# A change to a kernel

A Trainium2 kernel in raw Bass. Each change is traced through the code before it is run; then its result is given, and at the end why.

## The inputs

From the reference program:

~~~python
D_MODEL = 1024
BATCH = 1
SEQ = 256
DEPTH = 1
D_MIX = D_MODEL
D_MLSTM = D_MIX // 2
D_DIFF = D_MIX - D_MLSTM
ML_HEADS = 4
ML_HD = D_MLSTM // ML_HEADS
CONV_W = 4
CHUNK = 128
DA_HEADS = 4
DA_VD = D_DIFF // DA_HEADS
DA_QD = DA_VD // 2
Q_BLOCK = 128
REL_BUCKETS = 32
REL_MAX_DIST = 128
N_GROUPS = 4
EXP_PER_GROUP = 8
N_EXPERTS = N_GROUPS * EXP_PER_GROUP
TOP_K_FINE = 2
D_FF_EXP = 512
EPS = 1e-6
SUBLN_EPS = 1e-5
IN_COLS = 3 * D_MLSTM + 3 * D_DIFF
DEPTH_2 = 2
SSD_D_INNER = D_MODEL
SSD_HEADDIM = 64
SSD_HEADS = SSD_D_INNER // SSD_HEADDIM
SSD_GROUPS = 2
SSD_HPG = SSD_HEADS // SSD_GROUPS
SSD_STATE = 128
SSD_CONV = 4
SSD_CHUNK = 128
SSD_CONV_DIM = SSD_D_INNER + 2 * SSD_GROUPS * SSD_STATE
RET_HEADS = 4
RET_QK_DIM = 128
RET_HEAD_V = D_MODEL // RET_HEADS
RET_CHUNK = 128
ROPE_BASE = 10000.0
ATT_Q_HEADS = 16
ATT_KV_HEADS = 2
ATT_GROUP = ATT_Q_HEADS // ATT_KV_HEADS
ATT_HEAD_DIM = D_MODEL // ATT_Q_HEADS
WINDOW = 128
ATT_BLOCK = 128
N_BRANCH = 3
D_FF = 2816
def setup_inputs(seed=0):
    out = dict(first_inputs(seed))
    for name, value in second_inputs(seed + 1).items():
        if name != "x":
            out[name + "_2"] = value
    return out
def setup_inputs(seed=0):
    import zlib
    import numpy as np
    out = dict(_drawn_inputs(seed))
    spreads = {}
    factors = {'b_rg': 2.87, 'attn_sinks_2': 6.082}
    for name, (base, spread) in spreads.items():
        noise = np.random.default_rng([zlib.crc32(name.encode()), seed]).standard_normal(out[name].shape)
        drawn = base * np.exp(spread * noise) if base else spread * noise
        out[name] = __import__('jax').numpy.asarray(drawn.astype(out[name].dtype))
    for name, factor in factors.items():
        out[name] = (out[name] * factor).astype(out[name].dtype)
    return out
~~~

## The kernel

This version passes the check below. Parts that the changes do not touch are left out, as marked.

~~~python
from contextlib import ExitStack, contextmanager
import math
import concourse.bass as bass
import numpy as np
from concourse import mybir
P = 128
T = 256
TT = T // P
D = 1024
KT = D // P
UNIT = 2048
SLOTS = 6
BANKS = 8
NEG = -1e30
H1 = 4
EXPERTS = 32
GROUPS = 4
PER_GROUP = 8
FE = 512
CAP = 32
PASSES = T // CAP
QUAD = 4
QUADS = EXPERTS // QUAD
LAM_INIT = 0.8 - 0.6 * math.exp(-0.3 * 0)
EPS = 1e-6
SUBLN_EPS = 1e-5
LAYERS = 2
FF = 2816
FT = FF // P
SSD_H = 16
SSD_G = 2
CONV_T = 12
DT_ROWS = 48
RET_H = 4
ATT_H = 16
ATT_D = 64
ALU = mybir.AluOpType
ACT = mybir.ActivationFunctionType
AX = mybir.AxisListType
F32 = mybir.dt.float32
F32R = mybir.dt.float32r
I32 = mybir.dt.int32
AHEAD_UNITS = 2
END_AHEAD = AHEAD_UNITS + 1
HI_BUFFERS = AHEAD_UNITS + 1
FFN_HI_BUFFERS = HI_BUFFERS + 1
# ... lines 47 to 53 stand in the diff
GATE_TILE = 64
FIRST = [("g2", KT), ("convw", 16), ("convb", 4), ("mnorm", 4), ("mskip", 4), ("wgate", 12 * GATE_ROWS),
         ("bi", 1), ("bf", 1), ("lam", 256), ("danorm", 1), ("wroute", KT * 36), ("broute", 36),
         ("wmq", 512), ("wmk", 512), ("bias", 4 * (P + T))]
SECOND = [("decay", RET_H * 3 * P), ("cos", TT * 64), ("sin", TT * 64), ("bias", ATT_H * 2 * P)]
LAYER = [("gpre1", KT), ("gmix", KT), ("gpre2", KT), ("convw", CONV_T * 4), ("convb", CONV_T), ("wdt", KT * 16),
         ("gssd", KT), ("gret", KT), ("bgate", 3 * KT), ("dtbias", 1), ("alog", 1), ("dskip", KT), ("sinks", ATT_H)]
def offsets(table):
    out, at = {}, 0
    for name, n in table:
        out[name] = (at, n)
        at += n
    return out, at
def place(jobs, banks):
    where, uses = {}, [0] * banks
    for i, name in enumerate(jobs):
        if name is None:
            continue
        b = i % banks
        assert name not in where, name
        where[name] = (b, uses[b])
        uses[b] += 1
    return where, uses
FIRST_JOBS = ([f"n1.{i}" for i in range(4)]
              + ["c.0", "c.1", "v.0", "v.1", "qd.0"]
              + [f"mq.{i}" for i in range(2)] + [f"mk.{i}" for i in range(2)]
              + ["qd.1", "gates", "kd.0"] + [f"vtok.{t}" for t in range(2)]
              + ["kd.1", "gcol", "bc.0", "bc.1"]
              + [f"ds0.{c}" for c in range(2)] + [f"ds1.{hp}.{c}" for hp in range(2) for c in range(2)]
              + [f"ms.{h}" for h in range(4)]
              + [f"vdtok.{t}" for t in range(2)] + ["num.0", "num.1", "den", "daT.0", "daT.1", "daT.2"]
              + ["z.0", "dout.0", "dout.1", "z.1", "hT.0", "hT.1", None, None, "ydT.0", "ydT.1"]
              + [f"out.{n}.{t}" for n in range(2) for t in range(2)]
              + [f"n2.{i}" for i in range(4)] + ["route", "rank"])
PROJECTIONS = [f"{s}.{i}" for s in ("c", "v", "qd", "kd", "vd", "z") for i in range(2)]
OUT_SPLIT = [f"out.{n}.{u}" for u in range(2) for n in range(2)]
FIRST_SPLIT = PROJECTIONS[1:] + OUT_SPLIT
VD_UNITS = {"vd.0": None, "vd.1": "vdtok.1"}
FIRST_UNITS = ([(name, VD_UNITS.get(name, name)) for name in PROJECTIONS] + [(name, name if name.endswith(".1") else None) for name in OUT_SPLIT])
HIGH_HOME = dict(zip(FIRST_SPLIT, "MDLMDLMLMPLMPRM"))
FIRST_ORDER = {
    "act": [("n1.ss", 2), ("x_hi", 1), ("unit_hi", 2), ("lam_exp", 1), ("unit_hi", 3), ("cact", 1),
            ("unit_hi", 2), ("softplus", 1), ("unit_hi", 2), ("em", 1), ("me", 8), ("ds_exp", 16),
            ("unit_hi", 3), ("h_sq", 1), ("d_sq", 1), ("unit_hi", 1), ("y_hi", 2),
            ("unit_hi", 1), ("y_hi", 1), ("unit_hi", 1), ("n2.ss", 1), ("xcols_act", 2), ("n2.ss", 1), ("lg_exp", 2), ("le_exp", 1)],
    "dve": [("pad", 1), ("one", 2), ("n1.xn", 2), ("x_lo", 1), ("unit_lo", 1), ("lam_dots", 2), ("wroute", 1), ("unit_lo", 1), ("conv", 2),
            ("unit_lo", 1), ("conv", 2), ("unit_lo", 4),
            ("irow", 1), ("absf", 1), ("minf", 1), ("skip", 4), ("rows", 2), ("unit_lo", 1),
            ("ds_max", 3), ("unit_lo", 1), ("da", 1), ("unit_lo", 1), ("da", 1), ("unit_lo", 1), ("h_centred", 1), ("unit_lo", 1), ("h_var", 1), ("hn", 1),
            ("d_var", 1), ("ym", 1), ("y_lo", 1), ("unit_lo", 1), ("dn", 1), ("ym", 1), ("y_lo", 1), ("unit_lo", 1), ("y_lo", 1), ("unit_lo", 1),
            ("xcols", 2), ("n2.xn", 1),
            ("chosen", 1), ("lg_max", 1), ("n2.xn", 1), ("passes", 1), ("le_diff", 1)],
    "pool": [("n1.rstd", 2), ("h_rstd", 1), ("d_rstd", 1), ("n2.rstd", 2)],
# ... lines 107 to 113 stand in the diff
def is_wide(name, b, i):
    return (b, i) in WIDE["gb".index(name)]
def end_jobs(name, b, i):
    return [f"{name}.{b}.{i}.{n}" for n in "ab"] if is_wide(name, b, i) else [f"{name}.{b}.{i}"]
def fillers(n):
    return [None] * (-n % BANKS)
LAYER_JOBS = ([f"f1.n.{i}" for i in range(4)] + with_skips(ffn_in_jobs("f1"))
              + [f"f1.out.{n}.{t}" for n in range(2) for t in range(2)]
              + [f"mx.n.{i}" for i in range(4)]
              + [f"rq.{t}" for t in range(2)] + [f"rk.{t}" for t in range(2)]
              + [f"rv.{n}.{t}" for n in range(2) for t in range(2)]
              + [f"rg.{n}.{t}" for n in range(2) for t in range(2)]
              + [f"xbc.{i}" for i in range(6)]
              + [f"rqT.{i}" for i in range(2)] + [f"rkT.{i}" for i in range(2)]
              + ["dt"] + [f"z.{i}" for i in range(4)] + [f"rs.{h}" for h in range(4)]
              + ["dtcol", "cb.0", "cb.1"] + [f"xst.{i}" for i in range(4)]
              + [f"ro.{t}.{i}" for t in range(2) for i in range(2)]
              + [f"sbc.{i}" for i in range(4)] + [f"aq.{i}" for i in range(3)] + ["sy.0", "sy.1"]
              + [f"sbc.{i}" for i in range(4, 8)] + ["akv", "aq.3", "g.0.0", "sy.2", "sy.3"] + [f"rT.{i}" for i in range(4)] + ["avT"]
              + [f"as.0.{kv}.{i}" for i in range(2) for kv in range(2)] + ["g.0.1"]
              + [f"as.1.{kv}.{i}" for i in range(3) for kv in range(2)]
              + ["g.0.2"] + [f"as.1.{kv}.3" for kv in range(2)] + ["g.0.3"]
              + ["b.0.0", "ssum"] + [f"b.0.{i}" for i in range(1, 4)]
              + [f"ap.0.{kv}.{j}" for kv in range(2) for j in range(2)] + ["g.1.0", "ao.0.0", "ao.0.1"]
              + [f"ap.1.{kv}.{j}.{s}" for kv in range(2) for j in range(2) for s in range(2)] + ["g.1.1", "ao.1.0", "ao.1.1"]
              + [job for m in (1, 2) for a in ("g", "b") for i in range(4) if (a, m, i // 2) != ("g", 1, 0)
# ... lines 140 to 146 stand in the diff
END_SPLIT = ([f"{a}.{b}.{i}" for b in (1, 2) for a in ("g", "b") for i in range(4)]
             + [f"mx.out.{n}.{i}" for n in range(2) for i in range(2)])
END_HOME = [(6, None, 4, 5)[j % 4] for j in range(14)] + [4, 3, 5, 6, None, 4]
END_READ = (["b.0.1", "b.0.2", "ap.1.1.1.1", "ap.1.1.1.1"] + END_SPLIT[:10]
            + ["g.2.2", "g.2.3", "g.2.3", "b.2.0", "b.2.1", "b.2.2"])
MID_SPLIT = (("z.0", "zT", "xbc.3"), ("z.1", "ro", "rkT.1"), ("z.2", "columns", "dt"), ("z.3", "xdt", "xbc.4"),
             ("aq.0", "columns", "z.2"), ("aq.1", "rT", "rs.3"), ("aq.2", "columns", "aq.0"), ("akv", "rT", "aq.1"),
             ("aq.3", "columns", "aq.2"), ("g.0.0", "rT", "akv"), ("g.0.1", "columns", "aq.3"), ("g.0.2", "sw", "sy.3"),
             ("g.0.3", "columns", "g.0.1"), ("b.0.0", "sw", "g.0.2"), ("b.0.1", "aq", "as.1.1.3"), ("b.0.2", "columns", "g.0.3"),
             ("b.0.3", "sw", "b.0.0"))
MID_NAMES = [name for name, _, _ in MID_SPLIT]
FFN_SPLITS = FT + FT // 2 - WHOLE_UNITS
SPLIT_BEFORE = {"f1": 0, "mx": FFN_SPLITS, "mid": FFN_SPLITS + len(MIX_SPLIT),
                "end": FFN_SPLITS + len(MIX_SPLIT) + len(MID_SPLIT),
                "f2": FFN_SPLITS + len(MIX_SPLIT) + len(MID_SPLIT) + len(END_SPLIT)}
SPLITS = SPLIT_BEFORE["f2"] + FFN_SPLITS
def row_units(name, jobs):
    return [(f"{name}.0", None), (f"{name}.1", jobs)]
def ffn_units(f):
    return ([(f"{f}.in.{i}", f"{f}.in.{i}" if i < WHOLE_UNITS else f"{f}.in.{i}.b") for i in range(FT)]
            + [(f"{f}.out.{i}", None if i < FT // 2 - 1 else f"{f}.out.1.1") for i in range(FT // 2)])
LAYER_UNITS = (ffn_units("f1") + row_units("rq", "rq.1") + row_units("rk", "rk.1")
               + [u for r in ("rv", "rg") for n in range(2) for u in row_units(f"{r}.{n}", f"{r}.{n}.1")]
               + [(f"xbc.{i}", f"xbc.{i}") for i in range(6)] + [(f"z.{i}", f"z.{i}") for i in range(4)]
               + [(f"aq.{i}", f"aq.{i}") for i in range(3)] + [("akv", "akv"), ("aq.3", "aq.3")]
               + [(f"{a}.{m}.{i}", end_jobs(a, m, i)[-1]) for m in range(3) for a in ("g", "b") for i in range(4)]
               + [u for n in range(2) for u in row_units(f"mx.out.{n}", f"mx.out.{n}.1")]
               + ffn_units("f2"))
LAYER_PARTS = sum(end is None for _, end in LAYER_UNITS)
TWICE = 15
LAYER_SLOTS = [i % SLOTS if i < TWICE else 0 if i == TWICE else (i - 1) % SLOTS for i in range(len(LAYER_UNITS))]
FIRST_SLOTS = [i % SLOTS for i in range(len(FIRST_UNITS))]
class Banks:
    def __init__(self, full_sems, free_sems, jobs, base, l=None):
        self.full_sems, self.free_sems, self.base, self.l = full_sems, free_sems, base, l
        self.where, self.uses = place(jobs, BANKS)
    def bank(self, job):
        return self.where[job][0]
    def count(self, job, extra):
        b, use = self.where[job]
        n = self.base[b] + use + extra
        return n if self.l is None else self.l * self.uses[b] + n
    def full(self, job):
        return self.full_sems[self.bank(job)]
    def free(self, job):
        return self.free_sems[self.bank(job)]
# ... lines 193 to 196 left out
    def claim(self, pe, job):
        b, use = self.where[job]
        if self.base[b] + use:
            pe.wait_ge(self.free(job), self.count(job, 0))
# ... lines 201 to 205 left out
class Units:
    def __init__(self, landed_sems, parts_sem, units, slots, base, parts_base, B, l=None):
        self.landed_sems, self.parts_sem, self.base, self.B, self.l = landed_sems, parts_sem, base, B, l
        self.parts_base, self.slots = parts_base, slots
        self.names = [n for n, _ in units]
        self.ends = dict(units)
# ... lines 212 to 240 left out
        self.make, self.prefix, self.per, self.l, self.before = make, prefix, per, l, before
# ... lines 242 to 249 left out
    def at(self, name, k=1):
        self.asked[name] = max(k, self.asked.get(name, 0))
        n = k + self.before.get(name, 0)
        assert n > 0, name
        return self.sem(name), (n if self.l is None else self.l * self.per.get(name, 1) + n)
# ... lines 255 to 275 left out
    def at(self, name, k=1):
        engine, counts = self.where[name]
        return self.sems[engine], counts[k - 1]
# ... lines 279 to 297 left out
        self.area, self.at, self.high = area, 0, 0
# ... lines 299 to 337 left out
def project_columns(pe, B, U, ps, ring, job, unit, moving, ready=None):
# ... lines 339 to 348 left out
def project_rows(pe, B, U, ps, ring, jobs, units, held):
    for u, unit in enumerate(units):
        pe.wait_ge(*U.landed(unit))
        w = ring[U.slot(unit)].rearrange("p (k n) -> p k n", k=KT // 2)
        for t in range(TT):
            if u == 0:
                B.claim(pe, jobs[t])
            for k in range(KT // 2):
                kk = u * (KT // 2) + k
                mm = pe.matmul(ps[B.bank(jobs[t])][:], held[:, kk, t * P:(t + 1) * P], w[:, k, :],
                               start=kk == 0, stop=kk == KT - 1)
            if u == 1:
                mm.then_inc(B.full(jobs[t]), 1)
            elif t == TT - 1:
                mm.then_inc(U.parts_sem, 1)
def expert_load(sp, m, landed, experts, u, quad):
    block = [u in units for units in BLOCKS].index(True)
    at = BLOCKS[block].index(u) * UNIT
    sp.dma_start(m.expert_slots[slot_of(u)], experts[quad, block, :, at:at + UNIT]).then_inc(landed[landing(u)], 16)
def load_units(sp, U, ring, source, ring_read=None, after_first=None, wait_too=None):
# ... lines 369 to 371 left out
        before = U.before(i)
# ... lines 373 to 378 left out
        if after_first is not None and i in after_first:
# ... lines 380 to 799 left out
        at = GATE_TILE * (k % 2)
# ... lines 801 to 971 left out
    bank, chosen, before, ones = ps[B.bank("rank")], m.r.chosen, m.c["before"], m.c["ones"][:, 0:P]
# ... lines 973 to 1060 left out
EXPERT_LOADS = sorted([units for units in TOGETHER if units[0] not in ALONE] + [(u,) for u in ALONE])
# ... lines 1062 to 1081 left out
def read_out(turn, units):
    return turn * LOADS + max(read_by(u) for u in units)
def moe_select(dve, m, out, turn):
    at = turn * QUAD
# ... lines 1086 to 1144 left out
def moe_gather(pe, m, ps, M, ranked=None):
# ... lines 1146 to 1209 left out
def moe_loads(sp, m, B, U, F, M, landed, experts):
# ... lines 1211 to 1213 left out
    def load_when_read(turn, units, quad):
        sp.wait_ge(M["used"], read_out(turn, units))
        if len(units) == 1:
            load(units[0], quad)
        else:
            sp.dma_start(m.expert_pairs[slot_of(units[0]) // 2], experts[quad, BLOCKS.index(units)]).then_inc(
                landed[landing(units[0])], 16)
# ... lines 1221 to 1251 left out
    for units in EXPERT_LOADS:
        if units[0] in SECOND_IN:
            load_when_read(0, units, 0)
    sp.wait_ge(*F.at("passes"))
    turns = sp.value_load(m.r.turns_i[0:1, 0:1], min_val=QUADS, max_val=QUADS * PASSES)
    with sp.Fori(1, turns) as i:
        quad = i % QUADS
        for units in EXPERT_LOADS:
            load_when_read(i, units, bass.ds(quad, 1))
    return turns
BEFORE = {"f1": "f2", "mx": "f1", "f2": "mx"}
def passes_of(stationary, moving):
    return ((stationary[0], moving[0]), (stationary[0], moving[1]), (stationary[1], moving[0]))
def sofar(f, n):
    return n if f == "f2" else 0
# ... lines 1267 to 1279 left out
def split_columns(pe, B, ps, job, parts, moving, ready=None):
# ... lines 1281 to 1283 left out
def column_half(pe, B, ps, job, parts, moving, c, ready=None):
# ... lines 1285 to 1293 left out
def wide_columns(pe, B, ps, jobs, parts, both):
    for job in jobs:
        B.claim(pe, job)
    banks = [ps[B.bank(job)] for job in jobs]
# ... lines 1298 to 1303 left out
    for c, job in enumerate(jobs):
# ... lines 1305 to 1307 left out
def wide_end(pe, B, ps, jobs, parts, both, first):
    for job in jobs:
        B.claim(pe, job)
    banks = [ps[B.bank(job)][:] for job in jobs]
# ... lines 1312 to 1320 left out
            pe.matmul(halves[c][:, first], lo[c][:, k, :], both[k][:, first], start=False, stop=False)
    for c, job in enumerate(jobs):
        for k in range(1, KT):
            mm = pe.matmul(halves[c], hi[c][:, k, :], both[k], start=False, stop=k == KT - 1)
        mm.then_inc(B.full(job), 1)
def whole_half(pe, B, U, ps, m, job, unit, t, ready=None, between=None):
    pe.wait_ge(*U.landed(unit))
    w = m.ring[U.slot(unit)].rearrange("p (k n) -> p k n", k=KT)
    for c in range(2):
        if between and c == 1:
            between()
        out = ps[B.bank(job)][:, c * T + t * P:c * T + (t + 1) * P]
        for k in range(KT):
            if ready and c == 0 and k % 2 == 0:
                pe.wait_ge(*ready[k // 2])
            mm = pe.matmul(out, w[:, k, c * P:(c + 1) * P], m.hfull[:, k, t * P:(t + 1) * P], start=k == 0,
                           stop=k == KT - 1)
    if t == TT - 1:
        mm.then_inc(B.full(job), 1)
def ffn_unit_names(f):
    return [n for n, _ in ffn_units(f)]
def ffn_split_names(f):
    return ffn_unit_names(f)[WHOLE_UNITS:]
TURNED_BEFORE = {"f1": 0, "mx": 4, "f2": 8}
FFN_BEFORE = {"f1": 0, "f2": 2}
def rows_ready(F, f, t):
    return F.at(f"{BEFORE[f]}.xn", t + 1 if f != "f1" else t - 1)
def turn_half(pe, B, ps, m, F, f, t):
    pe.wait_ge(*rows_ready(F, f, t))
    for i in range(4):
        job = f"{f}.n.{i}"
        if t == 0:
            B.claim(pe, job)
        for k in range(2):
            mm = pe.transpose(ps[B.bank(job)][:, k * T + t * P:k * T + t * P + P],
                              m.xn[:, t, (2 * i + k) * P:(2 * i + k + 1) * P], m.c["ident"])
        mm.then_inc(F["turned"] if t == 0 else B.full(job), 1)
def turned(B, F, f, i, t):
    return F.at("turned", TURNED_BEFORE[f] + i + 1) if t == 0 else B.filled(f"{f}.n.{i}")
def half_of(ps, B, job, t):
    return split(ps[B.bank(job)][:], 2)[:, :, t * P:(t + 1) * P]
def ffn_tensor(pe, m, ps, B, U, F, f):
    units = ffn_unit_names(f)
    split_units = ffn_split_names(f)
    jobs = [f"{f}.in.{i}" for i in range(WHOLE_UNITS)]
    turn_half(pe, B, ps, m, F, f, 0)
# ... lines 1367 to 1376 stand in the diff
        wide_columns(pe, B, ps, [f"{f}.in.{i}.{n}" for n in "ab"], parts, m.both_r)
    def out_matmuls(parts, kk, n, t):
        job = f"{f}.out.{n}.{t}"
        turns = passes_of([x[:, kk, t * P:(t + 1) * P] for x in (m.hid_r, m.hidlo_r)],
                          [w[:, kk % 2, n * 512:(n + 1) * 512] for w in parts])
        for q, (x, w) in enumerate(turns):
            mm = pe.matmul(ps[B.bank(job)][:], x, w, start=kk + q == 0, stop=kk == FT - 1 and q == 2)
        return mm
    for n in range(2):
        for t in range(TT):
            B.claim(pe, f"{f}.out.{n}.{t}")
    held_from = FT // 2 - HELD_UNITS
    for i in range(held_from):
        parts = unit_parts(pe, m, U, F, f, split_units, FT + i - WHOLE_UNITS, m.whi_r, 2)
        for kk in (2 * i, 2 * i + 1):
            pe.wait_ge(*F.at("ffn_hid", sofar(f, FT) + kk + 1))
            for n in range(2):
                for t in range(TT):
                    mm = out_matmuls(parts, kk, n, t)
        mm.then_inc(U.parts_sem, 1)
    held = [unit_parts(pe, m, U, F, f, split_units, FT + i - WHOLE_UNITS, m.whi_r, 2) for i in range(held_from, FT // 2)]
    pe.wait_ge(*F.at("ffn_hid", sofar(f, FT) + FT))
    for t in range(TT):
        for n in range(2):
            for i in range(held_from, FT // 2):
                for kk in (2 * i, 2 * i + 1):
                    mm = out_matmuls(held[i - held_from], kk, n, t)
                if (t, n) == (1, 1) and i < FT // 2 - 1:
                    mm.then_inc(U.parts_sem, 1)
            mm.then_inc(B.full(f"{f}.out.{n}.{t}"), 1)
def ffn_scalar(act, step, m, ps, B, U, F, f, gain, next_unit, next_columns, written=None):
    units = ffn_split_names(f)
    ffn_columns_scalar(act, m, ps, B, F, f, gain, 1)
    ffn_parts_scalar(act, m, B, F, f)
    unit_hi(act, m, U, F, units, 1, m.whi_r)
    for i in range(FT):
        if i:
            unit_hi(act, m, U, F, units, i + 1, m.whi_r)
        e = m.fe[i % 2]
        if i < WHOLE_UNITS:
            job = f"{f}.in.{i}"
# ... lines 1418 to 1424 stand in the diff
                act.activation(out, ps[B.bank(job)][:, T:2 * T], ACT.Copy).then_inc(F["ffn_half"], 1)
                if n == "a":
                    act.wait_ge(*B.drained(job))
                    act.activation(e, e, ACT.Silu).then_inc(F["ffn_silu"], 1)
    for j in range(FT + 1, len(units)):
        unit_hi(act, m, U, F, units, j, m.whi_r)
    if next_unit:
        for j in range(NEXT_UNITS[f]):
            if NEXT_HOME[f][j] is not None:
                act.wait_ge(*U.given_back(units[len(units) - NEXT_HOME[f][j]]))
            next_unit(j)
    bridge_scalar(act, m, ps, B, F, f, next_columns, written)
def ffn_columns_scalar(act, m, ps, B, F, f, gain, t):
    for i in (1, 3):
        job = f"{f}.n.{i}"
        act.wait_ge(*turned(B, F, f, i, t))
        bank = half_of(ps, B, job, t)
        for k in range(2):
            kk = 2 * i + k
            ins = act.activation(m.hfull[:, kk, t * P:(t + 1) * P], bank[:, k, :], ACT.Copy, scale=gain[:, kk:kk + 1])
        ins.then_inc(F["whole_act"] if t == 0 else B.free(job), 1)
def ffn_parts_scalar(act, m, B, F, f):
    for t in range(TT):
        tokens = slice(t * P, (t + 1) * P)
        if t == 0:
            act.wait_ge(*F.at("whole", FFN_BEFORE[f] + 2))
            act.wait_ge(*F.at("whole_act", FFN_BEFORE[f] + 2))
        else:
            for i in range(4):
                act.wait_ge(*B.drained(f"{f}.n.{i}"))
        act.activation(m.both_r[:, :, tokens], m.hfull[:, :, tokens], ACT.Copy).then_inc(F["x_hi"], 1)
OUT_ORDER = ((0, 0), (1, 0), (0, 1), (1, 1))
def squared(F, f, n, t):
    return F.at(f"{f}.pss", OUT_ORDER.index((n, t)) + 1)
def bridge_scalar(act, m, ps, B, F, f, next_columns, written=None):
    for n, t in OUT_ORDER:
        job = f"{f}.out.{n}.{t}"
        act.wait_ge(*B.filled(job))
        act.activation(m.xn[:, t, n * 512:(n + 1) * 512], ps[B.bank(job)][:], ACT.Square, scale=D ** -0.5,
                       accum_out=m.halves[:, n, t:t + 1]).then_inc(F[f"{f}.pss"], 1)
        if n == 1 and written is None:
            if t == TT - 1 and next_columns:
                next_columns(0)
            act.wait_ge(*F.at(f"{f}.x", t + 1))
            act.activation(m.xn[:, t, :], m.x[:, t, :], ACT.Square, scale=D ** -0.5,
                           accum_out=m.ss[:, t:t + 1]).then_inc(F[f"{f}.ss"], 1)
def ffn_vector(dve, step, m, ps, B, U, F, f, gain, post, next_unit, next_columns, post_landed=None, written=None):
    units = ffn_split_names(f)
    ffn_columns_vector(dve, m, ps, B, F, f, gain, 1)
    ffn_parts_vector(dve, m, F, f)
    unit_lo(dve, m, U, F, f, units, 1, m.whi_r)
    for i in range(FT):
        if i:
            unit_lo(dve, m, U, F, f, units, i + 1, m.whi_r)
        e = m.fe[i % 2]
        if i < WHOLE_UNITS:
            job = f"{f}.in.{i}"
            dve.wait_ge(*F.at("ffn_silu", sofar(f, FT) + i + 1))
            dve.tensor_tensor(e, e, ps[B.bank(job)][:, T:2 * T], ALU.mult).then_inc(B.free(job), 1)
            dve.wait_ge(*B.drained(job))
        else:
            u = m.xn[:, i % 2, 0:T]
            for k, (n, out) in enumerate((("a", e), ("b", u))):
                job = f"{f}.in.{i}.{n}"
                dve.wait_ge(*F.at("ffn_half", sofar(f, 2 * (FT - WHOLE_UNITS)) + 2 * (i - WHOLE_UNITS) + k + 1))
                dve.tensor_tensor(out, out, ps[B.bank(job)][:, 0:T], ALU.add).then_inc(B.free(job), 1)
            dve.wait_ge(*B.drained(f"{f}.in.{i}.b"))
            dve.wait_ge(*F.at("ffn_silu", sofar(f, FT) + i + 1))
            step(dve.tensor_tensor(e, e, u, ALU.mult))
        step(dve.tensor_copy(m.hid_r[:, i, :], e))
        dve.tensor_tensor(m.hidlo_r[:, i, :], e, m.hid_r[:, i, :].bitcast(F32), ALU.subtract).then_inc(F["ffn_hid"], 1)
    for j in range(FT + 1, len(units)):
        unit_lo(dve, m, U, F, f, units, j, m.whi_r)
# ... lines 1498 to 1516 left out
def bridge_vector(dve, m, ps, B, F, f, post, weight, next_columns, written=None):
# ... lines 1518 to 1544 left out
def bridge_pool(pool, step, m, F, f, last=False):
# ... lines 1546 to 1554 left out
def layer_pool(pool, m, B, F, step, load_gain, load_next, last):
# ... lines 1556 to 1561 left out
    for i in range(4):
        pool.wait_ge(*B.drained(f"f2.n.{i}"))
    load_next()
    bridge_pool(pool, step, m, F, "f2", last)
CONV_PARTS = ((0, 8), (8, CONV_T))
def mix_tensor(pe, m, ps, B, U, F):
# ... lines 1568 to 1594 left out
    def split_rows(jobs, f, units, j, his, held, ready=None):
        for u in range(2):
            parts = unit_parts(pe, m, U, F, f, units, j + u, his, KT // 2)
            for t in range(TT):
                if u == 0:
                    B.claim(pe, jobs[t])
                mm = part_rows(jobs[t], parts, u, t, held, ready if t == 0 else None)
            if u == 0:
                mm.then_inc(U.parts_sem, 1)
    def rows_at_join(ready, between):
        parts = []
        for t in range(TT):
            for u, row in enumerate(("rq", "rq", "rk")):
                if t == 0:
                    parts.append(unit_parts(pe, m, U, F, "mx", MIX_SPLIT, u, m.mhi_r, KT // 2))
# ... lines 1610 to 1619 left out
        rest = unit_parts(pe, m, U, F, "mx", MIX_SPLIT, 3, m.mhi_r, KT // 2)
# ... lines 1621 to 1634 left out
    turn_half(pe, B, ps, m, F, "mx", 0)
    rows_at_join([[F.at("mx.cols", i + 1) for i in range(4)], [B.drained(f"mx.n.{i}") for i in range(4)]],
                 lambda: turn_half(pe, B, ps, m, F, "mx", 1))
    for a, name in enumerate(("rv.0", "rv.1", "rg.0", "rg.1")):
        split_rows([f"{name}.{t}" for t in range(TT)], "mx", MIX_SPLIT, 4 + 2 * a, m.mhi_r, moving)
    for i in range(6):
        job = f"xbc.{i}"
        B.claim(pe, job)
        split_columns(pe, B, ps, job, unit_parts(pe, m, U, F, "mx", MIX_SPLIT, 12 + i, m.mhi_r, KT), moving)
# ... lines 1644 to 1707 left out
    def spread(jobs):
        for i in jobs:
            B.claim(pe, f"sbc.{i}")
        for k in range(2):
            for i in jobs:
# ... lines 1713 to 1839 left out
def mix_unit_scalar(act, m, U, F, j):
    if j < len(MIX_SPLIT):
        unit_hi(act, m, U, F, MIX_SPLIT, j, m.mhi_r)
# ... lines 1843 to 1934 left out
    act.activation(m.omean, m.ov, ACT.Copy, scale=-1.0 / T).then_inc(F["o_mean"], 1)
    step(act.activation(m.oshift, m.ov, ACT.Copy, scale=-T ** -1.5))
# ... lines 1937 to 2093 left out
    at = 2 * ((i + 2) % 4)
# ... lines 2095 to 2107 left out
def mix_unit_vector(dve, m, U, F, j):
    if j < len(MIX_SPLIT):
        unit_lo(dve, m, U, F, "mx", MIX_SPLIT, j, m.mhi_r)
# ... lines 2111 to 2177 left out
    for at in (32, 64, 96):
# ... lines 2179 to 2355 left out
        branch(0, i)
        if i % 2:
            end_unit(i // 2)
    for t in range(TT):
        for kv in range(2):
            for j in range(2):
                for s in range(t + 1):
                    if (j + s) % 2 == 0:
                        turned_probs(dve, m, ps, B, F, t, kv, j, s)
        if t == 1:
            end_unit(2)
        for j in range(2):
            job = f"ao.{t}.{j}"
            dve.wait_ge(*B.filled(job))
            dve.tensor_copy(m.yatt[:, 4 * j:4 * j + 4, t * P:(t + 1) * P],
                            split(ps[B.bank(job)][:], 4)).then_inc(B.free(job), 1)
    for b in (1, 2):
        u = (b - 1) * 8 + END_AHEAD
        for i in range(4):
            end_unit(u + i)
            if b == 1 and i < 2:
                low(1 + i, m.ylo_r[i], (m.yret, m.yatt)[i], m.yhi_r[i])
            gate_sum(b, i)
        if b == 2:
            end_unit(u + 4)
        for i in range(4):
            end_unit(u + (4 if b == 1 else 5) + i)
            branch(b, i)
            if b == 2:
                c = slice(2 * i, 2 * i + 2)
                dve.wait_ge(*F.at("ysum", 4 + i + 1))
                dve.tensor_scalar(m.yhi_r[0][:, c, :], m.ysum[:, c, :], 0.5, None, ALU.mult).then_inc(F["sum_hi"], 1)
                dve.wait_ge(*F.at("sum_hi", i + 1))
                dve.scalar_tensor_tensor(out=m.sumlo_r[:, c, :], in0=m.ysum[:, c, :], scalar=0.5,
                                         in1=m.yhi_r[0][:, c, :].bitcast(F32), op0=ALU.mult,
                                         op1=ALU.subtract).then_inc(F["sum_lo"], 1)
    bridge_vector(dve, m, ps, B, F, "mx", m.post[:, 0:D], 1.0, next_columns)
    for j in range(NEXT_UNITS["mx"]):
        next_unit(j)
LAYER_PER = {f"{f}.{n}": k for f in ("f1", "mx", "f2")
             for n, k in (("ss", 2), ("rstd", 2), ("xn", 2), ("pss", 4), ("prstd", 2), ("x", 2))}
LAYER_PER.update({
             "rope": 4, "conv": CONV_T, "xc": 2, "dt_rows": 2, "decay": 32,
             "sw": 8, "ssd_gated": 4,
             "a_max": 2, "a_sink": 2, "a_sink_exp": 2, "a_exp": 32, "ap": 2, "ysum": 8})
LAYER_PER.update({"unit_hi": SPLITS, "unit_lo": SPLITS, "mx.hi": 8, "mx.cols": 4, "turned": 12,
# ... lines 2402 to 2408 stand in the diff
    m.half = sb("minus_half", [P, 8], F32)[:]
    m.ss = sb("sums", [P, TT], F32)[:]
    m.pr = sb("post_roots", [P, TT], F32)[:]
    m.halves = split(sb("half_sums", [P, 2 * TT], F32)[:], 2)
    at, n = offsets(CONST)
    m.const = sb("const", [P, n], F32)
    m.c = {k: m.const[:, o:o + w] for k, (o, w) in at.items()}
    second, n_second = offsets(SECOND)
    layer, n_layer = offsets(LAYER)
    kept = n_second
    total, n_tail = 33064, 4704
    m.turns = sb("turns", [P, 1], I32)[:]
    with both(F32) as sb_f32:
        hT, ring = sb_f32("columns", KT * T), sb_f32("ring", SLOTS * UNIT)
        m.xn = split(sb_f32("rows", TT * D), TT)
        area = sb_f32("work", total)
        tail = sb_f32("tail", n_tail)
    with both(F32R) as sb_f32r:
        hT_r, ring_r, rows_r, area_r = (sb_f32r("columns_parts", KT * T), sb_f32r("ring_parts", SLOTS * UNIT),
                                        sb_f32r("rows_parts", TT * D),
                                        sb_f32r("work_parts", 2 * FT * T + 2 * KT * T + HI_BUFFERS * UNIT))
        extra_at = total - kept - UNIT
        sb_f32r("between_parts", extra_at - 2 * FT * T - 2 * KT * T - HI_BUFFERS * UNIT)
        extra_r = sb_f32r("extra_parts", UNIT)
    with both(F32R) as sb_f32r:
        sb_f32r("ahead_parts", KT * T + SLOTS * UNIT)
        pair_r = sb_f32r("pair_parts", TT * D + HI_BUFFERS * UNIT + KT * T)
    rows_apart = (TT * D + HI_BUFFERS * UNIT) // (KT * T)
    pairs = pair_r.rearrange("p (h t k n) -> p k h t n", t=TT, k=KT, n=P)
    m.mboth_r = [pairs[:, k, ::rows_apart] for k in range(KT)]
    m.mh_r, m.mhlo_r = [pair_r[:, at:at + TT * D].rearrange("p (t k n) -> p t k n", t=TT, k=KT)
                        for at in (0, TT * D + HI_BUFFERS * UNIT)]
    m.hT, m.hrows, m.hT_r = split(hT, KT), split(hT, TT), split(hT_r, KT)
    m.ring, m.ring_r = ([v[:, s * UNIT:(s + 1) * UNIT] for s in range(SLOTS)] for v in (ring, ring_r))
    S = Memory(area)
    S.at = total - kept
    m.second_area = S.take(n_second)
    m.s = {k: m.second_area[:, o:o + w] for k, (o, w) in second.items()}
    S = Memory(tail)
    S.at = n_tail - n_layer - 3 * D
    m.post, m.post2 = S.take(2 * D), S.take(D)
    early_scores = tail[:, S.at - 2 * D:S.at]
    m.layer_area = S.take(n_layer)
    m.lp = {k: m.layer_area[:, o:o + w] for k, (o, w) in layer.items()}
    S = Memory(tail)
    S.at = 2 * UNIT
# ... lines 2455 to 2490 left out
    at, n = first["bias"][0] + first["bias"][1] - UNIT, UNIT
# ... lines 2492 to 2501 left out
    m.expert_slots = m.ring + area_slots + late_slots + tail_slots + [hT, area[:, at:at + UNIT]]
    slots_at = W.at - SLOTS * UNIT
    m.expert_pairs = [ring[:, i * 2 * UNIT:(i + 1) * 2 * UNIT] for i in range(SLOTS // 2)] \
        + [area[:, slots_at + i * 2 * UNIT:slots_at + (i + 1) * 2 * UNIT] for i in range(6)] + [tail[:, 0:2 * UNIT]]
    m.gained = [area_slots[2][:, i * D:(i + 1) * D] for i in range(TT)]
    m.spare = [area_slots[i].rearrange("p (n k d) -> p n k d", n=2, k=2) for i in (3, 0)]
    assert W.at + 6 * UNIT <= total and 2 * UNIT <= n_tail - n_layer
    in_first = W.at + 6 * UNIT
    m.junk = area[:, in_first - D:in_first]
    rest = Memory(area_slots[0])
    m.cpad = split(rest.take(4 * (T + 3)), 4)
    m.lamj = rest.take(128)
    rows_low = [rest.take(T) for _ in range(3)]
    assert rest.at <= UNIT
    halves = [[split(slot[:, i * 1024:(i + 1) * 1024], 4) for i in range(2)] for slot in area_slots]
    (mq, mk), (qd, kd) = halves[1], halves[2]
    m.dp = [v.rearrange("p (c h k) -> p c h k", c=2, h=H1) for v in (area_slots[4][:, 0:1024], area_slots[3])]
    v = halves[5][0]
    m.cols = {"mq": mq, "mk": mk, "qd": qd, "kd": kd, "v": v}
    m.cv, m.ez = [split(W.take(4 * T), 4) for _ in range(2)]
    m.frow = rows_low + [W.take(T) for _ in range(3)]
    me = W.take(H1 * 3 * P)
    m.me = split(me, H1)
    m.gcol, m.em = W.take(16), W.take(8)
    m.daT = split(W.take(3 * 4 * P), 3)
    m.xT = split(area[:, W.at:W.at + KT * T], KT)
    hm, hsq, yd = [W.take(8 * P) for _ in range(3)]
    vtok_at = W.at - TT * H1 * (P + 1)
    dsq = me[:, 0:8 * P]
    m.hm, m.hsq, m.ydh, m.dsqh = [split(v, 8) for v in (hm, hsq, yd, dsq)]
    m.yd, m.dsq = split(yd, TT), split(dsq, TT)
    yT = W.take(KT * T)
    m.yT = split(yT, KT)
    m.vtok = area[:, vtok_at:vtok_at + TT * H1 * (P + 1)].rearrange("p (t h n) -> p t h n", t=TT, h=H1)
    m.vdtok = split(yT[:, 4 * T:], TT)
    m.dmax, m.dsum, m.den, m.hv, m.dv, m.lam, m.dinv = [W.take(n) for n in (16, 16, 8, 8, 8, 5, 16)]
    assert W.at <= in_first - D, W.at
    W = Memory(area)
    R = Memory(area_r)
    shared_r = [R.take(UNIT) for _ in range(HI_BUFFERS)]
    m.hid_r, m.hidlo_r, m.both_r = split(R.take(FT * T), FT), split(R.take(FT * T), FT), split(R.take(KT * 2 * T), KT)
    m.whi_r = [shared_r[0], shared_r[1], hT_r, shared_r[2]]
    W.at = R.at
    m.fe = [W.take(T) for _ in range(2)]
    m.hfull = split(W.take(KT * T), KT)
    assert W.at <= extra_at
    W = Memory(area)
    R = Memory(area_r)
    R.at = HI_BUFFERS * UNIT
    m.mhi_r = [shared_r[2], extra_r, shared_r[0], shared_r[1]]
    R.take(KT * T)
    m.sumlo_r = split(area_r[:, 2 * UNIT:3 * UNIT], KT)
    m.ylo_r = [split(area_r[:, i * UNIT:(i + 1) * UNIT], KT) for i in (0, 1)]
    m.ehi_r = [hT_r if i is None else area_r[:, i * UNIT:(i + 1) * UNIT] for i in END_HOME]
    rt, zT, xdt, _ = [W.take(KT * T) for _ in range(4)]
    al = W.take(ATT_H * 2 * P)
    m.rope = al[:, 0:2048].rearrange("p (n t c) -> p n t c", n=2, t=TT)
    m.ro = split(al[:, 0:2048], TT)
    m.roh = split(al[:, 0:2048], 8)
    m.rg = split(al[:, 2048:4096], TT)
    m.rgh = split(al[:, 2048:4096], 8)
    m.al = [split(early_scores, ATT_H), split(al, ATT_H)]
    m.rT = rt.rearrange("p (n h t) -> p n h t", n=2, h=RET_H)
    m.yret = split(rt, KT)
    rv = W.take(TT * D)
    m.rv, m.aq, m.osqh = split(rv, TT), split(rv, KT), split(rv, 8)
    m.wdt_r = split(area_r[:, W.at + 1024:W.at + 1024 + KT * DT_ROWS], KT)
    rw = W.take(RET_H * 3 * P)
    m.rw, m.akv = split(rw, RET_H), rw[:, 0:512]
    conv = W.take(CONV_T * (T + 3) + CONV_T * T)
    m.xpad = split(conv[:, 0:CONV_T * (T + 3)], CONV_T)
    m.sw = split(conv[:, 0:8 * 3 * P], 8)
    m.xc = split(conv[:, CONV_T * (T + 3):], CONV_T)
    m.pT = conv[:, 0:4096]
    turned_at = W.at - CONV_T * (2 * T + 3)
    m.yhi_r = [split(area_r[:, turned_at + i * UNIT:turned_at + (i + 1) * UNIT], KT) for i in range(2)]
    assert turned_at % T == 0
    m.yboth_r = [area_r[:, i * UNIT:i * UNIT + turned_at + UNIT].rearrange("p (h n) -> p h n", n=T) for i in range(2)]
    apart = turned_at // T
    m.yboth_r = [[v[:, k:k + apart + 1:apart] for k in range(KT)] for v in m.yboth_r]
    homes = {"rT": area_r[:, 0:UNIT], "xdt": area_r[:, 2 * UNIT:3 * UNIT], "ro": area_r[:, 4 * UNIT:5 * UNIT],
             "rg": area_r[:, 5 * UNIT:6 * UNIT], "aq": area_r[:, 6 * UNIT:7 * UNIT],
             "sw": area_r[:, turned_at:turned_at + UNIT], "columns": hT_r, "zT": area_r[:, UNIT:2 * UNIT]}
    m.mid_r = [homes[home] for _, home, _ in MID_SPLIT]
    m.sg = m.xc[:, 4:12, :]
    m.zT = split(zT, KT)
    m.xdt, m.ysum = split(xdt, TT), split(xdt, KT)
    turned = W.take(KT * T)
    m.yatt = split(turned, KT)
    m.cb = split(turned[:, 0:2 * 3 * P], 2)
    m.drow = [turned[:, 6 * P + i * T:6 * P + (i + 1) * T] for i in range(4)]
    m.srs = turned[:, 6 * P + 4 * T:]
    m.rtmp = [split(rw[:, i * T:(i + 1) * T], RET_H) for i in range(2)]
    m.dcol, m.acol, m.hbg = W.take(64), W.take(1), W.take(24)
    m.ov, m.omean, m.oshift = [W.take(8) for _ in range(3)]
    m.amax, m.asum, m.asink = W.take(32), W.take(32), W.take(32)
    assert W.at <= extra_at, (W.at, extra_at)
    return m
def build(nc, x, const, first, second, layer, post, post2, normf, w_first, w_experts, w_layers, out):
    with ExitStack() as ctx:
# ... lines 2602 to 2610 left out
        ps = [ctx.enter_context(nc.psum_tensor(f"bank{b}", [P, 512], F32)) for b in range(BANKS)]
# ... lines 2612 to 2615 left out
        F = Progress(sem, FIRST_ORDER)
# ... lines 2617 to 2639 left out
        def _(sp):
# ... lines 2641 to 2655 left out
            for l in range(LAYERS):
                B, U, G = layer_parts(l)
                load_units(sp, U, m.ring, lambda i: w_layers[l, i], G.at("f2.pss", 0), None, last_experts if l == 0 else None)
# ... lines 2659 to 2664 left out
        def _(pool):
# ... lines 2666 to 2676 left out
            for t in range(TT):
                pool.wait_ge(*first_layer.at("f2.prstd", t + 1))
                pool.tensor_tensor(m.norms[:, t, :], m.norms[:, t, :], m.half[:, 0:2], ALU.pow).then_inc(
                    first_layer["f2.rstd"], 1)
            pool.wait_ge(*first_layer.at("f2.x", 2))
            pool.dma_start(m.post, post[0].to_broadcast([P, 2 * D])).then_inc(post_loads, 16)
            pool.dma_start(m.second_area, second).then_inc(table_loads, 16)
            for l in range(LAYERS):
# ... lines 2685 to 2690 left out
                step = Chain(pool, steps["pool"], first.n, POOL_STEPS, l)
                layer_pool(pool, m, B, G, step, load_gain, load_next, l == LAYERS - 1)
                assert step.n == POOL_STEPS - (TT if l == LAYERS - 1 else 0), step.n
# ... lines 2694 to 2697 left out
        def _(act):
# ... lines 2699 to 2714 left out
            square_rows(0, 1).then_inc(first_layer["f2.pss"], 1)
            square_gained(0, 1).then_inc(first_layer["f2.ss"], 1)
            square_rows(1, 0)
            square_gained(1, 0)
            square_rows(1, 1).then_inc(first_layer["f2.pss"], 1)
# ... lines 2720 to 2728 left out
            square_gained(1, 1).then_inc(first_layer["f2.ss"], 1)
            first_unit(0)
            for l in range(LAYERS):
                B, U, G = layers[l]
                step = Chain(act, steps["act"], first.n, ACT_STEPS, l)
                ffn_scalar(act, step, m, ps, B, U, G, "f1", m.lp["gpre1"], lambda j: mix_unit_scalar(act, m, U, G, j),
                           lambda t: mix_columns_scalar(act, m, ps, B, G, t))
                mix_scalar(act, step, m, ps, B, U, G,
                           lambda j: unit_hi(act, m, U, G, ffn_split_names("f2"), j, m.whi_r),
                           lambda t: ffn_columns_scalar(act, m, ps, B, G, "f2", m.lp["gpre2"], t))
                more = l + 1 < LAYERS
                ffn_scalar(act, step, m, ps, B, U, G, "f2", m.lp["gpre2"], (lambda j: first_unit(l + 1)) if more else None,
                           (lambda t: first_columns(l + 1)) if more else None, None if more else written)
                assert step.n == ACT_STEPS, step.n
# ... lines 2743 to 2745 left out
        def _(dve):
# ... lines 2747 to 2755 left out
            def roots_in(t):
                total, mean = m.norms[:, t, 0:1], m.means[:, t:t + 1]
                dve.wait_ge(*first_layer.at("f2.pss", t + 1))
# ... lines 2759 to 2761 left out
                dve.wait_ge(*first_layer.at("f2.ss", t + 1))
                first(dve.tensor_tensor(mean, m.gained_halves[:, 0, t:t + 1], m.gained_halves[:, 1, t:t + 1], ALU.add))
                dve.tensor_scalar(m.norms[:, t, 1:2], mean, m.norms[:, t, 1:2], EPS, ALU.mult, ALU.add).then_inc(
                    first_layer["f2.prstd"], 1)
# ... lines 2766 to 2773 left out
            def rows_out(t):
                dve.wait_ge(gained_first, t + 1)
                dve.wait_ge(gained, t + 1)
                dve.wait_ge(*first_layer.at("f2.rstd", t + 1))
                dve.tensor_scalar(m.xn[:, t, :], m.gained[t], m.norms[:, t, 0:1], m.norms[:, t, 1:2], ALU.mult,
                                  ALU.mult).then_inc(first_layer["f2.xn"], 1)
# ... lines 2780 to 2786 left out
            for t in range(TT):
                dve.tensor_scalar(m.x[:, t, :], m.gained[t], m.norms[:, t, 0:1], None, ALU.mult).then_inc(
                    first_layer["f2.x"], 1)
            first_unit(0)
            for l in range(LAYERS):
                B, U, G = layers[l]
                step = Chain(dve, steps["dve"], first.n, DVE_STEPS, l)
# ... lines 2794 to 2797 left out
                mix_vector(dve, step, m, ps, B, U, G,
                           lambda j: unit_lo(dve, m, U, G, "f2", ffn_split_names("f2"), j, m.whi_r),
                           lambda t: ffn_columns_vector(dve, m, ps, B, G, "f2", m.lp["gpre2"], t))
                more = l + 1 < LAYERS
                ffn_vector(dve, step, m, ps, B, U, G, "f2", m.lp["gpre2"], m.post2,
# ... lines 2803 to 2805 left out
                assert step.n == DVE_STEPS, step.n
# ... lines 2807 to 2809 left out
        def _(pe):
# ... lines 2811 to 2814 left out
            for l in range(LAYERS):
# ... lines 2816 to 2819 left out
                ffn_tensor(pe, m, ps, B, U, G, "f2")
# ... lines 2821 to 2823 left out
        for l, of_layer in enumerate(raised):
# ... lines 2825 to 2827 left out
            assert left_out == ([f"f2.{n}" for n in ("ss", "rstd", "xn", "x")] if l == LAYERS - 1 else []), left_out
# ... lines 2829 to 2837 left out
def on_few(v, at=0):
# ... lines 2839 to 2856 left out
def kernel(**inputs):
# ... lines 2858 to 2899 left out
    for l in range(LAYERS):
# ... lines 2901 to 2912 left out
        def gated(w_in):
            return column_units(w_in.reshape(D, 2, FT, P).transpose(0, 2, 1, 3).reshape(D, 2 * FF))
# ... lines 2915 to 2935 left out
    units = np.concatenate(up + [down], axis=1)
    arrays["w_experts"] = np.stack([np.concatenate([units[:, u] for u in block], axis=2) for block in BLOCKS], axis=1)
# ... lines 2938 to 2947 left out
~~~

## The check

Each version is built for the chip and then run in the instruction-level simulator with its race detector on. The run must end, and the outputs must be finite and agree with the reference within bounds. A version can fail by a data race, a semaphore race, a deadlock, NaN or inf, wrong values, a read of memory that it has not written, or a refusal by the build. The simulator fills memory that was never written with NaN and refuses most reads of bytes that still belong to an earlier tile.

## Change 1, to the kernel above

~~~diff
--- before.py
+++ after.py
@@ -47,7 +47,7 @@
 NEXT_UNITS = {"f1": 3, "mx": 1, "f2": 1}
 NEXT_HOME = {"f1": (FFN_HI_BUFFERS, None, FFN_HI_BUFFERS - 1), "f2": (FFN_HI_BUFFERS - 1,)}
 HELD_UNITS = 2
-WHOLE_UNITS = 2
+WHOLE_UNITS = 1
 CONST = [("ident", P), ("mask", P), ("ones", T), ("before", P), ("slot", QUAD * CAP), ("prior4", 4), ("prior8", 8), ("eps", 8),
          ("first", PASSES), ("g1", KT)]
 GATE_ROWS = 36
@@ -107,7 +107,7 @@
     "pe": [("xturned", 4)]}
 def ffn_in_jobs(f):
     return [f"{f}.in.{i}" for i in range(WHOLE_UNITS)] + [f"{f}.in.{i}.{n}" for i in range(WHOLE_UNITS, FT) for n in "ab"]
-SKIPPED = range(4, 18, 2)
+SKIPPED = range(4, 16, 2)
 def with_skips(jobs):
     return [n for job in jobs for n in ([None, job] if job in [f"f1.in.{i}.a" for i in SKIPPED] else [job])]
 WIDE = ([(1, 2), (1, 3)] + [(2, i) for i in range(4)], [(1, i) for i in range(4)] + [(2, i) for i in range(3)])
@@ -140,7 +140,7 @@
                  for job in end_jobs(a, m, i)] + fillers(len(WIDE[0]) + len(WIDE[1]))
               + [f"mx.out.{n}.{t}" for n in range(2) for t in range(2)]
               + [f"f2.n.{i}" for i in range(4)] + ffn_in_jobs("f2")
-              + [f"f2.out.{n}.{t}" for n in range(2) for t in range(2)])
+              + [f"f2.out.{n}.{t}" for n in range(2) for t in range(2)] + fillers(1))
 assert len(LAYER_JOBS) % BANKS == 0
 MIX_SPLIT = ([f"{r}.{i}" for r in ("rq", "rk") for i in range(2)]
              + [f"{r}.{n}.{i}" for r in ("rv", "rg") for n in range(2) for i in range(2)] + [f"xbc.{i}" for i in range(6)])
@@ -1367,10 +1367,8 @@
     B.claim(pe, jobs[0])
     whole_half(pe, B, U, ps, m, jobs[0], units[0], 0,
                [F.at(("whole", "whole_act")[i % 2], FFN_BEFORE[f] + i // 2 + 1) for i in range(4)])
-    B.claim(pe, jobs[1])
-    whole_half(pe, B, U, ps, m, jobs[1], units[1], 0, None, lambda: turn_half(pe, B, ps, m, F, f, 1))
+    turn_half(pe, B, ps, m, F, f, 1)
     whole_half(pe, B, U, ps, m, jobs[0], units[0], 1, [B.drained(f"{f}.n.{i}") for i in range(4)])
-    whole_half(pe, B, U, ps, m, jobs[1], units[1], 1)
     pe.wait_ge(*F.at("x_lo", FFN_BEFORE[f] + TT))
     for i in range(WHOLE_UNITS, FT):
         parts = unit_parts(pe, m, U, F, f, split_units, i - WHOLE_UNITS, m.whi_r, KT)
@@ -1418,7 +1416,8 @@
             act.wait_ge(*B.filled(job))
             act.activation(e, ps[B.bank(job)][:, 0:T], ACT.Silu).then_inc(F["ffn_silu"], 1)
         else:
-            act.wait_ge(*F.at("ffn_hid", sofar(f, FT) + i - 1))
+            if i >= len(m.fe):
+                act.wait_ge(*F.at("ffn_hid", sofar(f, FT) + i - 1))
             for n, out in (("a", e), ("b", m.xn[:, i % 2, 0:T])):
                 job = f"{f}.in.{i}.{n}"
                 act.wait_ge(*B.filled(job))
@@ -2402,7 +2401,7 @@
                   "whole": 4, "whole_act": 4, "x_hi": 4, "x_lo": 4, "gate_sum": 2 * len(WIDE[0]), "wide_gate": len(WIDE[0]), "g_half": 2 * len(WIDE[0]), "b_half": 2 * len(WIDE[1]), "end_hi": 2, "end_lo": 2, "cs_copies": 3,
                   "sum_hi": 4, "sum_lo": 4, "tap": 6, "ssd_hi": 4, "ssd_lo": 4, "ffn_hid": 2 * FT, "ffn_silu": 2 * FT, "ffn_half": 4 * (FT - WHOLE_UNITS)})
 LAYER_BEFORE = {f"f2.{n}": 2 for n in ("pss", "prstd", "x", "ss", "rstd", "xn")}
-DVE_STEPS, ACT_STEPS, POOL_STEPS = 129, 3, 19
+DVE_STEPS, ACT_STEPS, POOL_STEPS = 131, 3, 19
 def lay_out(sb, both):
     m = type("Views", (), {})()
     m.x = sb("x", [P, TT, D], F32)[:]
~~~

### Trace

1. Hunks in order.
 - `WHOLE_UNITS` goes 2 → 1: unit 1 of each feed-forward becomes a split unit with jobs `.a`/`.b`. It touches bank placement, `FFN_SPLITS`, the high-part buffers `whi_r`, and the ends in `ffn_units`.
 - `SKIPPED` loses its last member (16), so f1 has one `None` job fewer.
 - `LAYER_JOBS` gains `fillers(1)` after `f2.out`.
 - `ffn_tensor` drops the matmuls of `jobs[1]`; `turn_half(..., 1)` becomes a direct call between the two halves of `jobs[0]`.
 - `ffn_scalar` guards the `ffn_hid` wait with `i >= len(m.fe)`.
 - `DVE_STEPS` goes 129 → 131.

2. Job counts. f1 inputs were 2 + 40 = 42 plus 7 skips = 49; now they are 1 + 42 = 43 plus 6 = 49. Everything from `f1.out` to `f2.in.0` keeps its bank. The total grows by 8, so `assert len(LAYER_JOBS) % BANKS == 0` holds.

3. Banks in f1. `f1.n` 0–3, `in.0` 4, `in.1.a/b` 5/6, `in.2.a/b` 7/0, `in.3.a/b` 1/2, a skip, `in.4.a/b` 4/5. The last pair, `in.21`, sits at index 51/52, banks 3/4; `f1.out` is at 53–56, banks 5, 6, 7, 0; `mx.n` follows on 1–4. No `.a` shares a bank with its own `.b`, and the counts come from `place`. This closes for f1.

4. Banks in f2. The old f2 segment had 50 jobs ending at a multiple of 8, so it starts at bank 6: `f2.n` 6, 7, 0, 1, `in.0` 2. The old `f2.out` was 4–7; now it is 5, 6, 7, 0. The next layer's `f1.n.0` is on bank 0, the bank of `f2.out.1.1`. Can that close a cycle? `bridge_scalar` calls `next_columns(0)` after the square of (1, 1); that waits for `turned`, and the first transpose waits in `B.claim` until `f2.out.1.1` is freed. Whether VectorE frees it before its own `next_columns(0)` is in `bridge_vector`, whose body is left out. This stays possible, not shown.

5. TensorE order. `turn_half(..., 1)` makes no claim at t = 1 and writes the other halves of the `n` banks. `whole_half` at t = 0 has waited for `whole` and `whole_act`, two each, so the t = 0 reads of those banks are over. No cross-engine bank conflict arises. The second `whole_half` keeps its `B.drained` waits. In bank 4 each `start` follows a finished column range of the same bank; the Trainium skill's PSUM page says the flag clears bits, not data, so finished sums stand.

6. The ACT guard. At i = 1 the wait would ask `ffn_hid` for 0 in f1, which `assert n > 0` refuses. Skipped, what protects `m.fe[1]` and `m.xn[:, 1, 0:T]`? ACT first waits for `B.filled` of `in.1.a`, and for `in.1.b` before writing `xn`. Those matmuls follow the t = 1 transposes, the readers of `xn` row 1; the TensorE page states that matmuls complete in program order. At i = 2 the wait is for 1, which covers `fe[0]`; at i = 3 for 2, which covers `fe[1]` and `xn[:, 1]`; at i = 21 for 20. Closed.

7. Counters. `ffn_half` has per-layer total `4 * (FT - WHOLE_UNITS)` = 84, that is 42 per feed-forward, and VectorE waits for 2(i − 1) + k + 1: 1 and 2 at i = 1, up to 42 at i = 21. VectorE has one more `step` (the `e * u` product) per feed-forward, two per layer, giving 131. ACT gains no `step`. Closed.

8. High-part buffers. `FFN_SPLITS` was 22 + 11 − 2 = 31 and is now 32. `m.whi_r = [shared_r[0], shared_r[1], hT_r, shared_r[2]]` has four entries. The bodies of `unit_hi` and `unit_parts` are left out, so their indexing needs a test. Take buffer j mod 4 with the old length 31: the last four units are 27 → `shared_r[2]`, 28 → `shared_r[0]`, 29 → `shared_r[1]`, 30 → `hT_r`. The following mix units use `m.mhi_r = [shared_r[2], extra_r, shared_r[0], shared_r[1]]`, and `NEXT_HOME["f1"]` is (4, None, 3), so mix 0 waits for units[27] and mix 2 for units[28]. Both are exactly the last owners of `shared_r[2]` and `shared_r[0]`, and None fits `extra_r`. For f2, (3,) gives 28, the owner of `shared_r[0]`, the next unit 0's buffer. The rotation is confirmed by three printed entries.

9. The same with 32. The last four are 28 → `shared_r[0]`, 29 → `shared_r[1]`, 30 → `hT_r`, 31 → `shared_r[2]`. `NEXT_HOME` is not altered. Mix 0 still goes to `shared_r[2]`, and ACT waits only `U.given_back(units[32 - 4])`, unit 28. The owner is now unit 31. Mix 2 waits for unit 29, later than 28, so it is safe; f2's entry waits for 29 as well, also safe.

10. Does anything else hold back mix 0 until unit 31 is read? Unit 31 is `f1.out.10` (21 + 10). `held_from` is 9, so i = 9 and 10 are held: TensorE reads them in the closing `for t ... for n` loop, after i = 8. Unit 28 is i = 7, given back two steps earlier. ACT writes unit 31's high part inside `for j in range(FT + 1, len(units))`, then waits for unit 28 and runs `next_unit(0)`, which is `mix_unit_scalar(..., 0)` and writes `m.mhi_r[0]`.

11. Could the landing of `rq.0` supply the order? It is unit 33 of the layer, ring slot (33 − 1) % 6 = 2. The earlier tenant of slot 2 is unit 27, `f1.out.5`, read well before i = 10. The bridge's wait on `B.filled(f1.out...)` would order the write, but `bridge_scalar` runs after the `next_unit` loop. Nothing printed orders the ACT write to `shared_r[2]` against the TensorE reads of `held[1]` there.

12. Does it happen in time? When unit 28 is given back, TensorE still has i = 8 (24 matmuls) and then the held matmuls, whose last `kk` uses unit 31 in every (t, n). The `rq.0` weights can land early, so the write falls before or among those reads in layer 0, the first feed-forward.

13. Weighing. The space is unchanged, and the guard, step counts and f1 placement close. The fault met first is step 9: an unordered ACT write to `shared_r[2]` while TensorE still reads unit 31's high part from it, at the end of f1 of the first layer. Wrong values would follow from the same overwrite, but the race detector should name it first. The possible cycle of step 4 lies a layer later. The forecast is a data race in SBUF.

Verdict before the run: it fails with a data race (chance of passing: 8 in 100).

### Result

The version failed with a data race.

~~~text
RaceCondition: Single-core race (core 0)
WRITE(work_parts) without proper synchronization with prior op READ(work_parts) which is DVE instruction #454, but this WRITE is only synchronized with DVE instructions through #451.
Prior Instruction I-4278 : DVE TensorTensor wait:S[b_unit_hi]>=32 out=[dt.float32r@ring_parts_set+2048:[[12288, 128], [1, 2048]]] in=[dt.float32@ring_set+2048:[[12288, 128], [1, 2048]], dt.float32@work_parts_set+4096:[[21504, 128], [1, 2048]]] op=AluOpType.subtract  update:S[b_unit_lo]++1
Current Instruction I-1502 : ACT Activation wait:S[slot2_landed]>=144 out=[dt.float32r@work_parts_set+4096:[[21504, 128], [1, 2048]]] in=[dt.float32@ring_set+4096:[[12288, 128], [1, 2048]], 0, 1, 0] func=ActivationFunctionType.Copy  update:S[b_unit_hi]++1
~~~

## Trying a fix

Steps 9 to 12: I-1502 writes rq.0 into `shared_r[2]` (work_parts+4096) while I-4278, DVE #454, reads unit 31 there; ACT is synchronized through #451. Mix 0 must wait for unit 31. Moving the fillers before `f2.out` also removes step 4's possible bank-0 cycle.

~~~diff
--- before.py
+++ after.py
@@ -46,5 +46,5 @@
 FFN_HI_BUFFERS = HI_BUFFERS + 1
 NEXT_UNITS = {"f1": 3, "mx": 1, "f2": 1}
-NEXT_HOME = {"f1": (FFN_HI_BUFFERS, None, FFN_HI_BUFFERS - 1), "f2": (FFN_HI_BUFFERS - 1,)}
+NEXT_HOME = {"f1": (1, None, FFN_HI_BUFFERS - 1), "f2": (FFN_HI_BUFFERS - 1,)}
 HELD_UNITS = 2
 WHOLE_UNITS = 1
@@ -140,6 +140,6 @@
                  for job in end_jobs(a, m, i)] + fillers(len(WIDE[0]) + len(WIDE[1]))
               + [f"mx.out.{n}.{t}" for n in range(2) for t in range(2)]
-              + [f"f2.n.{i}" for i in range(4)] + ffn_in_jobs("f2")
-              + [f"f2.out.{n}.{t}" for n in range(2) for t in range(2)] + fillers(1))
+              + [f"f2.n.{i}" for i in range(4)] + ffn_in_jobs("f2") + fillers(1)
+              + [f"f2.out.{n}.{t}" for n in range(2) for t in range(2)])
 assert len(LAYER_JOBS) % BANKS == 0
 MIX_SPLIT = ([f"{r}.{i}" for r in ("rq", "rk") for i in range(2)]
~~~

Waiting for `units[32 - 1]` orders the write after TensorE's last use of unit 31, hence likely after VectorE's #454. TensorE finishes `f1.out` without mix unit 0, so this wait should close no cycle. Seven fillers before `f2.out` restore its banks 4 to 7, and the total stays a multiple of 8. Bank 4 is then shared with `f2.in.21.b`, drained without any output job. The left-out body of `given_back` and later buffer users remain the risk. Chance of passing: 77 in 100.

The patched version passed the check.

The run confirms the new wait: the race is gone. The patched version was not run on a chip. This cures the fault, but mix 1 and 2, written next on ACT, now also wait, likely for `f1.out.1.1`. "Mix 0 must wait for unit 31" holds only while `m.mhi_r[0]` is `shared_r[2]`; a freed buffer there would do. No run tested the filler move alone; how `given_back` waits was a guess.

## Why change 1 failed

The deciding rule is that the writing engine must be synchronized with a buffer's last readers on other engines before it writes the buffer again; it comes from the code and the message. A wait indexed from the end of the list names that last owner only for a matching list length. With 31 units it named unit 27, which protected the passing kernel. The Trainium skill's architecture page says engines run in parallel and synchronize only by semaphores, so a chip could compute a wrong low part too.

The trace in hindsight. The forecast was right, and step 9 decided it. Step 13 misnames the reported pair: "while TensorE still reads unit 31's high part"; the message names VectorE's subtraction against ACT's write. Steps 10 to 12 follow only the later TensorE reads and omit VectorE's earlier one; those TensorE reads look equally unordered, but the message does not report them.

Step 8's rotation was inferred, since `unit_hi` is left out; offset 4096 for both accesses agrees with it. Step 4's possible cycle rested on the left-out body of `bridge_vector`. The failing run stopped in the first layer, so the cycle was neither met nor ruled out; the patched version does not have that bank overlap.

To carry over. When a change alters the length of a list whose items rotate through buffers, recompute who last owns each buffer at the hand-over, and check that every wait indexed from the end of the list names that owner or an item given back later, as mix 2's wait for unit 29 does for `shared_r[0]`, and that it covers all of the owner's readers, the low-part subtraction included.
